# A change to a kernel

A Trainium2 kernel in Tile for eight cores. Each change is traced through the code before it is run; then its result is given, and at the end why.

## The inputs

From the reference program:

~~~python
D_MODEL = 1024
BATCH = 1
SEQ = 1024
DEPTH = 1
N_ATTN_HEADS = 8
HEAD_DIM = 64
ATTN_WIDTH = N_ATTN_HEADS * HEAD_DIM
N_CONV_GROUPS = 8
CONV_GROUP_DIM = 64
CONV_WIDTH = N_CONV_GROUPS * CONV_GROUP_DIM
CONV_KSIZE = 3
D_FF = 2816
Q_BLOCK = 128
N_SUBLAYERS = 3
N_MOD = 3
EPS = 1e-6
FFN_RES_WEIGHT = 0.5
MIX_IN_WIDTH = 3 * CONV_WIDTH + 3 * ATTN_WIDTH + 2 * D_MODEL
kernel_name = "hybrid_shortconv_stickbreaking_macaron_block"
_drawn_inputs = setup_float32
def setup_float32(seed: int = 0) -> dict:
    key = jax.random.key(0)
    ks = jax.random.split(key, 24)
    f32 = jnp.float32
    L, D = DEPTH, D_MODEL
    def nrm(k, shape, s):
        return jax.random.normal(k, shape, f32) * s
    return {
        "x": nrm(ks[0], (BATCH, SEQ, D), 1.0),
        "c": nrm(ks[1], (BATCH, D), 1.0),
        "w_ada": nrm(ks[2], (L, D, N_SUBLAYERS * N_MOD * D), 0.5 * D ** -0.5),
        "b_ada": nrm(ks[3], (L, N_SUBLAYERS * N_MOD * D), 0.02),
        "norm1_g": 1.0 + nrm(ks[4], (L, D), 0.02),
        "ffn1_w_gu": nrm(ks[5], (L, D, 2 * D_FF), D ** -0.5),
        "ffn1_w_down": nrm(ks[6], (L, D_FF, D), D_FF ** -0.5),
        "norm2_g": 1.0 + nrm(ks[7], (L, D), 0.02),
        "w_mix_in": nrm(ks[8], (L, D, MIX_IN_WIDTH), D ** -0.5),
        "b_merge": nrm(ks[9], (L, 2, D), 0.02),
        "conv_w": nrm(ks[10], (L, CONV_KSIZE, CONV_WIDTH), CONV_KSIZE ** -0.5),
        "w_conv_out": nrm(ks[11], (L, CONV_WIDTH, D), CONV_WIDTH ** -0.5),
        "w_attn_out": nrm(ks[12], (L, ATTN_WIDTH, D), ATTN_WIDTH ** -0.5),
        "w_out": nrm(ks[13], (L, D, D), D ** -0.5),
        "norm3_g": 1.0 + nrm(ks[14], (L, D), 0.02),
        "ffn2_w_gu": nrm(ks[15], (L, D, 2 * D_FF), D ** -0.5),
        "ffn2_w_down": nrm(ks[16], (L, D_FF, D), D_FF ** -0.5),
        "final_g": 1.0 + nrm(ks[17], (D,), 0.02),
    }
def setup_float32(seed=0):
    import zlib
    import numpy as np
    out = dict(_drawn_inputs(seed))
    spreads = {}
    factors = {'norm1_g': 8.0,
     'norm2_g': 7.217,
     'b_merge': 8.0,
     'norm3_g': 64.0,
     'final_g': 8.093,
     'w_attn_out': 3.04}
    for name, (base, spread) in spreads.items():
        noise = np.random.default_rng([zlib.crc32(name.encode()), seed]).standard_normal(out[name].shape)
        drawn = base * np.exp(spread * noise) if base else spread * noise
        out[name] = __import__('jax').numpy.asarray(drawn.astype(out[name].dtype))
    for name, factor in factors.items():
        out[name] = (out[name] * factor).astype(out[name].dtype)
    return out
def setup_inputs():
    return {k: jnp.asarray(v).astype(jnp.bfloat16) for k, v in setup_float32(0).items()}
~~~

## The kernel

This version passes the check below. Parts that the changes do not touch are left out, as marked.

~~~python
import concourse.bass as bass
import concourse.tile as tile
from concourse import mybir
BF = mybir.dt.bfloat16
F32 = mybir.dt.float32
ALU = mybir.AluOpType
AF = mybir.ActivationFunctionType
AX = mybir.AxisListType
GROUPS = [list(range(8))]
ALL = ("core_a", "core_b", "hbm")
P = 128
H = 64
EPS = 1e-6
HS = 2816 // 8
HT = ((0, 128), (128, 128), (256, 96))
NEG = -1.0e30
def input_shard_spec():
    return {
        "x": (None, ALL, None),
        "c": (None, ALL),
        "w_ada": (None, ALL, None),
        "ffn1_w_down": (None, ALL, None),
        "ffn2_w_down": (None, ALL, None),
    }
def kernel(tc, ins, outs):
    nc = tc.nc
# ... lines 27 to 40 stand in the diff
        tc.sbuf_pool(name="ap", bufs=1) as ap,
        tc.sbuf_pool(name="sp", bufs=3) as sp,
        tc.psum_pool(name="pb", bufs=4) as pb,
        tc.psum_pool(name="pa", bufs=2) as pa,
        tc.manual_schedule(engines={mybir.EngineType.PE, mybir.EngineType.Activation, mybir.EngineType.DVE}),
    ):
        def b1(name, shape=None, dt=F32):
            return pb.tile(shape or [P, 512], dt, name=name, tag="b1")
        def b2(name):
            return pa.tile([P, 1024], F32, name=name, tag="b2")
        craw = ap.tile([P, 1], BF, name="craw")
        load(craw[:], ins["c"][0, :].rearrange("(p o) -> p o", o=1))
        xr = ap.tile([P, 1024], BF, name="xr", tag="t0")
        load(xr[:], ins["x"][0, :, :])
        wada = wp.tile([P, 9216], BF, name="wada", tag="Wg")
        load(wada[:, 0:2048], ins["w_ada"][0, :, 0:2048])
        vec = ap.tile([P, P], BF, name="vec")
        load(vec[0:72, :], ins["b_ada"][0, :].rearrange("(j p) -> j p", p=P))
        for i, nm in enumerate(("norm1_g", "norm2_g", "norm3_g")):
            load(vec[72 + 8 * i:80 + 8 * i, :], ins[nm][0, :].rearrange("(j p) -> j p", p=P))
        load(vec[96:112, :], ins["b_merge"][0, :, :].rearrange("t (j p) -> (t j) p", p=P), eng=nc.gpsimd)
        load(vec[112:124, :], ins["conv_w"][0, :, :].rearrange("t (j p) -> (t j) p", p=P), eng=nc.gpsimd)
        fgr = ap.tile([8, P], BF, name="fgr")
        load(fgr[:], ins["final_g"][:].rearrange("(j p) -> j p", p=P), eng=nc.gpsimd)
        def load_gu(nm, tag, depth=0):
            w = wp.tile([P, 8, 2, HS], BF, name=nm + "_s", tag=tag)
            src = ins[nm][0, :, :].rearrange("(k p) (g n) -> p k g n", p=P, g=2)
            for k in range(8):
                load(w[:, k, :, :], src[:, k, :, bass.ds(pid * HS, HS)], depth)
            return w
        def load_dn(nm, tag, depth=0):
            w = wp.tile([P, 3, 1024], BF, name=nm + "_s", tag=tag)
            src = ins[nm][0, :, :]
            for t in range(2):
                load(w[:, t, :], src[t * P:(t + 1) * P, :], depth)
            load(w[0:96, 2, :], src[256:352, :], depth)
            return w
        D = 3
        wgu1 = load_gu("ffn1_w_gu", "wgu1")
        wd1 = load_dn("ffn1_w_down", "wd1", D)
        for i in range(2048, 9216, 1024):
            load(wada[:, i:i + 1024], ins["w_ada"][0, :, i:i + 1024], D)
        ident = ap.tile([P, P], BF, name="ident")
        nc.gpsimd.memset(ident[:], 0.0)
        nc.gpsimd.affine_select(out=ident[:], in_=ident[:], pattern=[[-1, P]], compare_op=ALU.not_equal,
                                fill=1.0, base=0, channel_multiplier=1)
        nhalf = ap.tile([P, 1], F32, name="nhalf")
        nc.vector.memset(nhalf[:], -0.5)
        epst = ap.tile([P, 1], F32, name="epst")
        nc.vector.memset(epst[:], EPS)
        ones = ap.tile([P, P], BF, name="ones")
        nc.vector.memset(ones[:], 1.0)
        neg1 = ap.tile([P, P], BF, name="neg1")
        nc.vector.memset(neg1[:], -1.0)
        zer = ap.tile([P, P], BF, name="zer")
        nc.vector.memset(zer[:], 0.0)
        hsel = ap.tile([P, 2], F32, name="hsel")
        nc.vector.memset(hsel[:], 0.0)
        nc.vector.memset(hsel[0:64, 0:1], 1.0)
        nc.vector.memset(hsel[64:128, 1:2], 1.0)
        hmask = ap.tile([P, 1], F32, name="hmask")
        nc.vector.tensor_copy(hmask[:], hsel[:, bass.ds(pidv % 2, 1)])
        halo = ap.tile([P, 9, 8], F32, name="halo")
        nc.vector.memset(halo[:, 0, :], 0.0)
        tri = ap.tile([P, P], BF, name="tri")
        nc.gpsimd.affine_select(out=tri[:], in_=neg1[:], pattern=[[-1, P]], compare_op=ALU.is_gt,
                                fill=0.0, base=0, channel_multiplier=1)
# ... lines 108 to 113 stand in the diff
        nc.vector.tensor_copy(chl[:, 0:1], cact[:])
        nc.vector.tensor_tensor(chl[:, 1:2], cact[:], chl[:, 0:1], ALU.subtract)
        vecT = ap.tile([P, 124], F32, name="vecT")
        mod = ap.tile([P, 72], F32, name="mod")
        def ada(lo, hi, tag):
            n = hi - lo
            ps = b1("psada" + tag)
            for j in range(lo, hi):
                nc.tensor.matmul(ps[:, 2 * (j - lo):2 * (j - lo) + 2], lhsT=wada[:, j * P:(j + 1) * P], rhs=chl[:],
                                 start=True, stop=True)
            mine = ap.tile([P, n], F32, name="mine" + tag)
            nc.vector.tensor_reduce(mine[:], ps[:, 0:2 * n].rearrange("p (n t) -> p n t", t=2), AX.X, ALU.add)
            every = ap.tile([P, 8, n], F32, name="every" + tag)
            with tc.collective(replica_groups=GROUPS, shared_outs=[every[:]], sems=1, stream="ada" + tag) as cc:
                (recv,) = cc.sems
                inc = cc.remote_dma_broadcast_einops(every[:], mine[:], remote_sem=recv, repeat="R p f -> S p R f")
                cc.wait_inc(recv, inc, acquire=[every[:]])
            return lo, hi, every
        def ada_sum(lo, hi, every):
            red = ap.tile([P, hi - lo], F32, name="red%d" % lo)
            nc.vector.tensor_reduce(red[:], every[:].rearrange("p r f -> p f r"), AX.X, ALU.add)
            nc.vector.tensor_tensor(mod[:, lo:hi], red[:], vecT[:, lo:hi], ALU.add)
        def gscale(i):
            gs = ap.tile([P, 8], F32, name="gs%d" % i)
            nc.vector.scalar_tensor_tensor(gs[:], in0=mod[:, 24 * i + 8:24 * i + 16], scalar=1.0,
                                           in1=vecT[:, 72 + 8 * i:80 + 8 * i], op0=ALU.add, op1=ALU.mult)
            return gs
        def gate_half(i):
            gh = ap.tile([P, 8], F32, name="gh%d" % i)
            nc.vector.tensor_scalar(gh[:], mod[:, 24 * i + 16:24 * i + 24], 0.5, None, ALU.mult)
            return gh
        junk = sp.tile([P, 1024], BF, name="junk", tag="w2", bufs=2)
        ssq = ap.tile([P, 1], F32, name="ssq")
        nc.scalar.activation(junk[:], xr[:], AF.Square, accum_out=ssq[:])
        ms = ap.tile([P, 1], F32, name="ms")
        nc.vector.tensor_scalar(ms[:], ssq[:], 1.0 / 1024, EPS, ALU.mult, ALU.add)
        inv1 = ap.tile([P, 1], F32, name="inv1")
        nc.gpsimd.tensor_tensor(inv1[:], ms[:], nhalf[:], ALU.pow)
        ada_a = ada(0, 16, "a")
        psv = b1("psv", [P, P], BF)
        nc.tensor.transpose(psv[:, 0:124], vec[0:124, :], ident[0:124, 0:124])
        xn = ap.tile([P, 1024], BF, name="xn", tag="t1")
# ... lines 156 to 167 stand in the diff
            nc.tensor.transpose(pst2[:, d * P:(d + 1) * P], xr[:, d * P:(d + 1) * P], ident[:])
        nc.scalar.copy(xT[:].rearrange("p a b -> p (a b)"), pst2[:])
        psf = b1("psf", [P, 8], BF)
        nc.tensor.transpose(psf[:], fgr[:], ident[0:8, 0:8])
        ada_sum(*ada_a)
# ... lines 173 to 178 stand in the diff
                incs = []
                for i in range(chunks):
                    s = slice(i * m, (i + 1) * m)
                    incs.append(cc.remote_dma_broadcast_einops(
                        dst[:, n, s, :, :], src[:, s, n * H:(n + 1) * H], remote_sem=cc.sems[i],
                        repeat="R p k f -> S p k R f"))
                for i in range(chunks):
                    cc.wait_inc(cc.sems[i], incs[i], acquire=[dst[:, n, i * m:(i + 1) * m, :, :]])
        xna = ap.tile([P, 2, 8, 8, H], BF, name="xna", tag="A2")
        for n in range(2):
            gather(xnT, xna, n, 4, "xg%d" % n)
        def mod1(n):
# ... lines 191 to 197 stand in the diff
            return slice(n * H, (n + 1) * H)
        def cols(v, m, f):
            return v.unsqueeze(2).broadcast_to([P, m, f])
        def gate_up(u, wgu, hT, n, t, hook=None):
            h0, hn = HT[t]
            pg, pu = b1("pg"), b1("pu")
            for g, ps in ((0, pg), (1, pu)):
                for k in range(8):
                    nc.tensor.matmul(ps[0:hn, :], lhsT=wgu[:, k, g, h0:h0 + hn],
                                     rhs=u[:, n, k, :, :].rearrange("p r f -> p (r f)"), start=k == 0, stop=k == 7)
                if g == 0 and hook is not None:
                    hook()
# ... lines 210 to 216 stand in the diff
                    pd = b1("pd")
                    for t, (h0, hn) in enumerate(HT):
                        nc.tensor.matmul(pd[:], lhsT=wd[0:hn, t, d * P:(d + 1) * P], rhs=hT[0:hn, t, n, :],
# ... lines 220 to 238 stand in the diff
            f = rs.stop - rs.start
            t = sp.tile([P, 8, f], F32, name="hn", tag="w2", bufs=2)
            nc.vector.tensor_tensor(t[:], h[:, :, rs], cols(gs[:], 8, f), ALU.mult)
            return t
        def inverse_rms(sq, inv, rs, after=None):
            f = rs.stop - rs.start
            pss = b1("pss")
            for d in range(8):
                nc.tensor.matmul(pss[:, 0:f], lhsT=ones[:], rhs=sq[:, d, :], start=d == 0, stop=d == 7)
            rt = sp.tile([P, H], F32, name="rt", tag="rt", bufs=2)
            nc.scalar.activation(rt[:, 0:f], pss[:, 0:f], AF.Sqrt, scale=1.0 / 1024, bias=epst[:])
            if after is not None:
                table(after, rt[:, 0:1])
            nc.vector.reciprocal(inv[:, rs], rt[:, 0:f])
        def modulated(n, t, inv, i, u, m=4):
            for c in range(0, 8, m):
                w = sp.tile([P, m, H], F32, name="mw", tag="ccs", bufs=2)
                nc.vector.tensor_tensor(w[:], t[:, c:c + m, :], inv[:, rows(n)].unsqueeze(1).broadcast_to([P, m, H]), ALU.mult)
                nc.vector.tensor_tensor(u[:, c:c + m, rows(n)], w[:], cols(mod[:, 24 * i + c:24 * i + c + m], m, H), ALU.add)
        h1 = ap.tile([P, 8, P], F32, name="h1", tag="hA")
        u2 = ap.tile([P, 8, P], BF, name="u2", tag="umod")
        inv2 = ap.tile([P, P], F32, name="inv2")
        hT1 = ap.tile([P, 3, 2, 512], BF, name="hT1", tag="hT")
        recv1 = ap.tile([P, 2, 8, 8, H], BF, name="recv1", tag="A4")
        mod1(0)
        for t in range(2):
            gate_up(xna, wgu1, hT1, 0, t)
        mod1(1)
# ... lines 267 to 285 stand in the diff
            load(wcv[:, k, :], wmi[:, k, 0:1536], D)
        wqk = wp.tile([P, 8, 1024], BF, name="wqk", tag="Wqkv_a")
        for k in range(8):
            load(wqk[:, k, :], wmi[:, k, 1536:2560], D)
        wv = wp.tile([P, 8, 512], BF, name="wv", tag="Wqkv_b")
        for k in range(0, 8, 2):
            load(wv[:, k:k + 2, :], wmi[:, k:k + 2, 2560:3072], D)
# ... lines 293 to 311 stand in the diff
                                 rhs=ident[0:124, bias + c:bias + c + 1].broadcast_to([124, H]), start=True, stop=False)
            for k in range(8):
                nc.tensor.matmul(ps[:, c, :], lhsT=w[:, k, c0 + c * P:c0 + (c + 1) * P],
                                 rhs=u2[:, k, rows(n)], start=bias is None and k == 0, stop=k == 7)
        vc = ap.tile([P, 4, P + 2], F32, name="vc")
        cbs = ap.tile([P, 4, P], F32, name="cbs")
        def conv_in(n):
            pcc = b1("pcc", [P, 8, H])
            for c in range(8):
                column(pcc, wcv, 512, c, n)
            ccs = sp.tile([P, 4, H], F32, name="ccs", tag="ccs", bufs=2)
            nc.scalar.copy(ccs[:], pcc[:, 0:4, :])
            pcb = b1("pcb", [P, 4, H])
            for c in range(4):
                column(pcb, wcv, 0, c, n)
            nc.scalar.copy(cbs[:, :, rows(n)], pcb[:])
            return lambda: nc.vector.tensor_tensor(vc[:, :, 2 + n * H:2 + (n + 1) * H], pcc[:, 4:8, :], ccs[:], ALU.mult)
        th = ap.tile([P, 16, P], F32, name="th")
        def gate_steps(n):
            for g in range(2):
                pgt = b1("pgt", [P, 8, H])
                for c in range(8):
                    column(pgt, wgt, g * 1024, c, n, bias=96 + 8 * g)
                    if c == 7:
                        nc.scalar.copy(th[:, 8 * g:8 * g + 8, rows(n)], pgt[:])
                    yield
        def gate_tanh(n):
# ... lines 339 to 353 stand in the diff
        next(qk0)
        sq = new_sq()
        residual(1, recv1, h1, xT, gh1, sq, range(8))
        hs = scaled(h1, gs2, rows(1))
        vc0()
        inverse_rms(sq, inv2, rows(1), AF.Softplus)
        next(qk0)
        modulated(1, hs, inv2, 1, u2)
        next(qk0)
        for _ in qk_in(1):
            pass
        pv = b1("pv")
# ... lines 366 to 372 stand in the diff
        with tc.collective(replica_groups=GROUPS, shared_outs=[qt[:], kt[:], vh[:]], sems=3, stream="qkv") as cc:
            incs = []
            for i, (dst, src) in enumerate(((kt, qks[:, 1, :, :, :]), (qt, qks[:, 0, :, :, :]), (vh, vs[:]))):
                s = src.rearrange("p c t f -> p (c t) f") if i < 2 else src
# ... lines 377 to 382 stand in the diff
        with tc.collective(replica_groups=GROUPS, shared_outs=[halo[:, 1:9, :]], sems=1, stream="halo") as cc:
            i0 = cc.remote_dma_broadcast_einops(halo[:, 1:9, :], hal[:].rearrange("p a b -> p (a b)"),
                                                remote_sem=cc.sems[0], repeat="R p f -> S p R f")
            cc.wait_inc(cc.sems[0], i0, acquire=[halo[:, 1:9, :]])
        qf = qt[:].rearrange("p r f -> p (r f)")
        kz = ap.tile([P, 1024], BF, name="kz", tag="t2")
        nc.vector.tensor_scalar(kz[:], kt[:].rearrange("p r f -> p (r f)"), hmask[:, 0:1], None, ALU.mult)
        vv = ap.tile([P, 8, 2, 64], BF, name="vv")
        for i in range(2):
            nc.vector.tensor_copy(vv[:, :, i, :], vh[:])
        def banks(lo):
            return [(a, b) for a, b in ((lo, 512), (max(lo, 512), 1024)) if a < b]
        def segs(lo):
            return [(lo, lo + P)] + banks(lo + P)
        tris = ap.tile([P, 8192], BF, name="tris", tag="A4")
        spo = [sum(1024 - i * P for i in range(j)) - j * P for j in range(8)]
        sao = [4608 + sum(896 - i * P for i in range(j)) - (j + 1) * P for j in range(7)]
        att = wp.tile([P, 4608 + 4 * 1024], BF, name="att", tag="Wconv")
        def spt(j, a, b):
            return tris[:, spo[j] + a:spo[j] + b]
        def sall(j, a, b):
            return tris[:, sao[j] + a:sao[j] + b]
        def dt(j, a, b):
            return att[:, spo[j] + a:spo[j] + b]
        fill = (x for n in range(2) for x in gate_steps(n))
        for j in range(7, -1, -1):
            lo = j * P
            ps = b2("pz")
            for a, b in segs(lo):
                diag = a == lo
                nc.tensor.matmul(ps[:, a:b], lhsT=kz[:, lo:lo + P], rhs=qf[:, a:b], start=True, stop=not diag)
                if diag:
                    nc.tensor.matmul(ps[:, a:b], lhsT=ident[:], rhs=maskn[:], start=False, stop=True)
            spf = sp.tile([P, 1024], F32, name="spf", tag="spf", bufs=2)
            nc.scalar.activation(spf[:, lo:1024], ps[:, lo:1024], AF.Softplus, scale=0.125)
            nc.vector.scalar_tensor_tensor(dt(j, lo, 1024), in0=ps[:, lo:1024], scalar=0.125, in1=spf[:, lo:1024],
                                           op0=ALU.mult, op1=ALU.subtract)
            nc.gpsimd.tensor_copy(spt(j, lo, 1024), spf[:, lo:1024])
            if j > 0:
                nc.vector.tensor_copy(sall(j - 1, lo, lo + P), spt(j, lo, lo + P))
                if j < 7:
                    nc.vector.tensor_tensor(sall(j - 1, lo + P, 1024), sall(j, lo + P, 1024), spt(j, lo + P, 1024), ALU.add)
# ... lines 425 to 429 left out
        po = [b1("po0"), b1("po1")]
        for n in range(2):
            nc.tensor.matmul(po[n][:], lhsT=zer[:], rhs=qf[:, n * 512:(n + 1) * 512], start=True, stop=False)
        def exponent(j):
            lo = j * P
            ps = b2("pe")
            for a, b in segs(lo):
                nc.tensor.matmul(ps[:, a:b], lhsT=ident[:], rhs=dt(j, a, b), start=True, stop=False)
                if a > lo:
                    nc.tensor.matmul(ps[:, a:b], lhsT=neg1[:], rhs=sall(j, a, b), start=False, stop=False)
                nc.tensor.matmul(ps[:, a:b], lhsT=tri[:], rhs=spt(j, a, b), start=False, stop=True)
            at = att[:, 4608 + (j % 4) * 1024:5632 + (j % 4) * 1024]
            nc.scalar.activation(at[:, lo:1024], ps[:, lo:1024], AF.Exp)
# ... lines 443 to 448 left out
        at = exponent(7)
# ... lines 450 to 455 left out
        nc.vector.tensor_copy(vc[:, :, 0:2], halo[:, bass.ds(pidv, 1), :].rearrange("p o (a b) -> p (o a) b", a=4))
        yc = ap.tile([P, 4, P], BF, name="yc")
        for a in range(4):
            t0 = sp.tile([P, P], F32, name="cv", tag="ccs", bufs=2)
            nc.vector.tensor_scalar(t0[:], vc[:, a, 0:P], vecT[:, 112 + a:113 + a], None, ALU.mult)
            for i in range(1, 3):
                nc.vector.scalar_tensor_tensor(t0[:], in0=vc[:, a, i:P + i], scalar=vecT[:, 112 + 4 * i + a:113 + 4 * i + a],
                                               in1=t0[:], op0=ALU.mult, op1=ALU.add)
            nc.vector.tensor_tensor(yc[:, a, :], cbs[:, a, :], t0[:], ALU.mult)
        def outproj(w, y, n, d0, name):
            ps = b1(name, [P, 4, H])
            for d in range(4):
                for k in range(4):
                    nc.tensor.matmul(ps[:, d, :], lhsT=w[:, k, (d0 + d) * P:(d0 + d + 1) * P], rhs=y[:, k, rows(n)],
                                     start=k == 0, stop=k == 3)
            return ps
        def gated(g, d0, ps, n):
            t = th[:, 8 * g + d0:8 * g + d0 + 4, rows(n)]
            nc.vector.scalar_tensor_tensor(t, in0=t, scalar=1.0, in1=ps[:], op0=ALU.add, op1=ALU.mult)
        def conv_out(n):
            for d0 in (0, 4):
                gated(0, d0, outproj(wco, yc, n, d0, "pya"), n)
        weighted(0, at)
        os_ = ap.tile([P, 8, P], BF, name="os_", tag="t2")
        of = os_[:].rearrange("p a b -> p (a b)")
        nc.scalar.copy(of[:, 0:512], po[0][:])
        nc.vector.tensor_copy(of[:, 512:1024], po[1][:])
        og = ap.tile([P, 8, P], BF, name="og", tag="t0")
        with tc.collective(replica_groups=GROUPS, shared_outs=[og[:]], sems=1, stream="og") as cc:
            i0 = cc.remote_dma_broadcast_einops(og[:], os_[:], remote_sem=cc.sems[0], rearrange="R p S f -> S p R f")
            cc.wait_inc(cc.sems[0], i0, acquire=[og[:]])
        og2 = ap.tile([P, 4, P], BF, name="og2")
        ogv = og[:].rearrange("p (a t) f -> p a t f", t=2)
        conv_out(0)
        nc.vector.tensor_copy(og2[0:64, :, :], ogv[0:64, :, 0, :])
        nc.vector.tensor_copy(og2[64:128, :, :], ogv[64:128, :, 1, :])
        conv_out(1)
        h2 = ap.tile([P, 8, P], F32, name="h2", tag="hB")
        inv3 = ap.tile([P, P], F32, name="inv3")
        u3 = ap.tile([P, 8, P], BF, name="u3", tag="t0")
        u3a = wp.tile([P, 2, 8, 8, H], BF, name="u3a", tag="Wconv")
        mg = ap.tile([P, 8, P], BF, name="mg", tag="t1")
        def merged(n, d0):
            gated(1, d0, outproj(wao, og2, n, d0, "pyb"), n)
            nc.vector.tensor_tensor(mg[:, d0:d0 + 4, rows(n)], th[:, d0:d0 + 4, rows(n)], th[:, 8 + d0:12 + d0, rows(n)], ALU.add)
        hs = [sp.tile([P, 8, H], F32, name="hn", tag="w2", bufs=2) for n in range(2)]
        sqs = [new_sq() for n in range(2)]
        def mixed(n, d0):
            pw = b1("pw", [P, 4, H])
            for d in range(d0, d0 + 4):
# ... lines 506 to 532 stand in the diff
        inv4 = ap.tile([P, P], F32, name="inv4")
        oT = ap.tile([P, 8, P], BF, name="oT", tag="t2")
        oall = [wp.tile([H, 8, 1024], BF, name="oall0", tag="Wg"), wp.tile([32, 8, 1024], BF, name="oall1", tag="Wconv"),
                wp.tile([32, 8, 1024], BF, name="oall2", tag="Wqkv_a")]
        outv = outs[0][0, :, :].rearrange("(r p) d -> p r d", p=P)
        def write_out(i, hf, rs):
# ... lines 539 to 550 stand in the diff
                nc.sync.dma_start(out=outv[rs], in_=oall[i][:])
            return send
        def down4(q, name, between):
            rv = recv2[:, 1, :, :, :].rearrange("p d r f -> p (d r f)")[:, q * 2048:(q + 1) * 2048]
            rv = rv.rearrange("p (c r e f) -> p c r e f", c=4, r=8, e=2)
            with tc.collective(replica_groups=GROUPS, shared_outs=[rv], sems=4, stream=name) as cc:
                incs = []
                for c in range(4):
                    pd = b1("pd")
                    for e in range(2):
                        d = 2 * c + e
                        for t, (h0, hn) in enumerate(HT):
                            nc.tensor.matmul(pd[:, e * 256:(e + 1) * 256], lhsT=wd2[0:hn, t, d * P:(d + 1) * P],
                                             rhs=hT2[0:hn, t, 1, :].rearrange("p (r f) -> p r f", f=H)[:, :, q * 32:(q + 1) * 32],
                                             start=t == 0, stop=t == 2)
                    part = sp.tile([P, 8, 2, 32], BF, name="part", tag="part", bufs=8)
                    nc.scalar.copy(part[:], pd[:].rearrange("p (e r f) -> p r e f", e=2, r=8))
                    incs.append(cc.remote_dma_broadcast_einops(
                        rv[:, c, :, :, :], part[:], remote_sem=cc.sems[c], rearrange="R p S e f -> S p R e f"))
                    between(c)
                for c in range(4):
                    cc.wait_inc(cc.sems[c], incs[c], acquire=[rv[:, c, :, :, :]])
            return rv
        def reduce4(q, rv, c, sq):
            ys = b1("ys", [P, 2, 32])
            rs = slice(H + q * 32, H + (q + 1) * 32)
            for r in range(8):
                nc.tensor.matmul(ys[:].rearrange("p a b -> p (a b)"), lhsT=ident[:], rhs=rv[:, c, r, :, :].rearrange("p e f -> p (e f)"),
                                 start=r == 0, stop=r == 7)
            for e in range(2):
                d = 2 * c + e
                nc.vector.scalar_tensor_tensor(h3[:, d, rs], in0=ys[:, e, :], scalar=gh3[:, d:d + 1],
                                               in1=h2[:, d, rs], op0=ALU.mult, op1=ALU.add)
            nc.scalar.activation(sq[:, 2 * c:2 * c + 2, :], h3[:, 2 * c:2 * c + 2, rs], AF.Square)
        def norm3_rest():
            inverse_rms(sqs[1], inv3, rows(1), AF.Silu)
            modulated(1, hs[1], inv3, 2, u3)
            gather(u3, u3a, 1, 4, "ug1")
        gate_up(u3a, wgu2, hT2, 0, 0, norm3_rest)
        gate_up(u3a, wgu2, hT2, 0, 1)
# ... lines 591 to 613 stand in the diff
~~~

## The check

Each version is built for the chip and then run in the instruction-level simulator with its race detector on. The run must end, and the outputs must be finite and agree with the reference within bounds. A version can fail by a data race, a semaphore race, a deadlock, NaN or inf, wrong values, a read of memory that it has not written, or a refusal by the build. The simulator fills memory that was never written with NaN and refuses most reads of bytes that still belong to an earlier tile. Tile gives a tile its slot at its first write; tiles of one tag take their slots in the order in which the code first writes them, while other ready work may be reordered; a deadlock over slots is found when the kernel is built. The race detector takes semaphore waits and drains, with what follows from them, as order. Queue order serves between TensorE's matmuls and transposes, except in the row-tile case below; on another engine it does not order a compute instruction's write after an earlier compute instruction's read, whatever the distance. It also counts as data races, when nothing orders them, two engines on one PSUM bank and 32-partition quadrant, reads included; two matmuls from different row tiles of one tiling mode into one bank and quadrant; and two Pool instructions in which different Q7 cores both read or both write the same 16 partitions, the cores being counted from each operand's start partition. A wait on an engine's compute instruction covers its earlier compute instructions. Most reads of SBUF or PSUM bytes last written under another tensor's name are refused, padding included.

## Change 1, to the kernel above

~~~diff
--- before.py
+++ after.py
@@ -27,14 +27,17 @@
     pid = nc.sync.partition_id()
     pidv = nc.vector.partition_id()
     paced = []
-    def load(out, in_, depth=0, eng=None):
+    def load(out, in_, depth=0, eng=None, after=None):
         i = (eng or nc.sync).dma_start(out=out, in_=in_)
+        prev = [after] if after is not None else []
         if depth:
             if len(paced) >= depth:
-                tc.add_manual_dep(i.ins, paced[-depth].ins.name,
-                                  mybir.DependencyInfo(mybir.DependencyClass.Sync, mybir.DependencyReason.DATA),
-                                  reason="pace weight loads")
+                prev.append(paced[-depth])
             paced.append(i)
+        for p in prev:
+            tc.add_manual_dep(i.ins, p.ins.name,
+                              mybir.DependencyInfo(mybir.DependencyClass.Sync, mybir.DependencyReason.DATA),
+                              reason="pace weight loads")
         return i
     with (
         tc.sbuf_pool(name="wp", bufs=1) as wp,
@@ -108,6 +111,11 @@
         maskn = ap.tile([P, P], BF, name="maskn")
         nc.gpsimd.affine_select(out=maskn[:], in_=zer[:], pattern=[[1, P]], compare_op=ALU.is_gt,
                                 fill=NEG, base=0, channel_multiplier=-1)
+        scr = ap.tile([P, 1], F32, name="scr")
+        def warm(n, src):
+            ps = b1("warm")
+            for i in range(n):
+                nc.tensor.matmul(ps[:], lhsT=zer[:], rhs=src, start=True, stop=True)
         cact = ap.tile([P, 1], F32, name="cact")
         nc.scalar.activation(cact[:], craw[:], AF.Silu)
         chl = ap.tile([P, 2], BF, name="chl")
@@ -156,12 +164,12 @@
         nc.vector.tensor_scalar(xn[:], xr[:], inv1[:, 0:1], None, ALU.mult)
         nc.vector.tensor_copy(vecT[:], psv[:, 0:124])
         xnT = ap.tile([P, 8, P], BF, name="xnT", tag="t2")
-        pst = b1("pst", [P, 1024], BF)
-        for d in range(8):
-            nc.tensor.transpose(pst[:, d * P:(d + 1) * P], xn[:, d * P:(d + 1) * P], ident[:])
         xnf = xnT[:].rearrange("p a b -> p (a b)")
-        nc.vector.tensor_copy(xnf[:, 0:512], pst[:, 0:512])
-        nc.scalar.copy(xnf[:, 512:1024], pst[:, 512:1024])
+        for c in range(2):
+            pst = b1("pst", [P, 512], BF)
+            for d in range(4):
+                nc.tensor.transpose(pst[:, d * P:(d + 1) * P], xn[:, (4 * c + d) * P:(4 * c + d + 1) * P], ident[:])
+            (nc.vector.tensor_copy, nc.scalar.copy)[c](xnf[:, c * 512:(c + 1) * 512], pst[:])
         xT = ap.tile([P, 8, P], BF, name="xT")
         pst2 = b1("pst2", [P, 1024], BF)
         for d in range(8):
@@ -173,6 +181,7 @@
         gs1 = gscale(0)
         fgT = ap.tile([P, 8], F32, name="fgT")
         nc.vector.tensor_copy(fgT[:], psf[:])
+        warm(8, xn[:, 0:512])
         def gather(src, dst, n, chunks, name):
             m = 8 // chunks
             with tc.collective(replica_groups=GROUPS, shared_outs=[dst[:, n, :, :, :]], sems=chunks, stream=name) as cc:
@@ -191,7 +200,6 @@
             for k in range(8):
                 v = xna[:, n, k, :, :].rearrange("p r f -> p (r f)")
                 nc.vector.tensor_scalar(v, v, gs1[:, k:k + 1], mod[:, k:k + 1], ALU.mult, ALU.add)
-        scr = ap.tile([P, 1], F32, name="scr")
         def table(func, after):
             nc.scalar.activation(scr[0:after.shape[0], :], after, func, scale=0.0, bias=epst[0:after.shape[0], :])
         def rows(n):
@@ -210,7 +218,8 @@
             sg = sp.tile([P, 512], F32, name="sg", tag="spf", bufs=2)
             nc.scalar.activation(sg[0:hn, :], pg[0:hn, :], AF.Silu)
             nc.vector.tensor_tensor(hT[0:hn, t, n, :], pu[0:hn, :], sg[0:hn, :], ALU.mult)
-        def down(hT, wd, recv, n, name):
+        def down(hT, wd, recv, n, name, hooks={}):
+            copies = []
             with tc.collective(replica_groups=GROUPS, shared_outs=[recv[:, n, :, :, :]], sems=8, stream=name) as cc:
                 incs = []
                 for d in range(8):
@@ -220,19 +229,28 @@
                                          start=t == 0, stop=t == 2)
                     part = sp.tile([P, 8, H], BF, name="part", tag="part", bufs=8)
                     pf = part[:].rearrange("p a b -> p (a b)")
-                    nc.scalar.copy(pf, pd[:])
+                    copies.append(nc.scalar.copy(pf, pd[:]))
                     incs.append(cc.remote_dma_broadcast_einops(
                         recv[:, n, d, :, :], part[:], remote_sem=cc.sems[d], rearrange="R p S f -> S p R f"))
+                    if d in hooks:
+                        hooks[d]()
                 for d in range(8):
                     cc.wait_inc(cc.sems[d], incs[d], acquire=[recv[:, n, d, :, :]])
+            return copies
         def residual(n, recv, h, hprev, gh, sq, ds):
-            for d in ds:
-                ysum = sp.tile([P, H], F32, name="ysum", tag="ysum", bufs=2)
-                nc.vector.tensor_reduce(ysum[:], recv[:, n, d, :, :].rearrange("p r f -> p f r"), AX.X, ALU.add)
+            def add(d, ysum):
                 nc.vector.scalar_tensor_tensor(h[:, d, rows(n)], in0=ysum[:], scalar=gh[:, d:d + 1],
                                                in1=hprev[:, d, rows(n)], op0=ALU.mult, op1=ALU.add)
                 if d % 2:
                     nc.scalar.activation(sq[:, d - 1:d + 1, :], h[:, d - 1:d + 1, rows(n)], AF.Square)
+            last = None
+            for d in ds:
+                ysum = sp.tile([P, H], F32, name="ysum", tag="ysum", bufs=2)
+                nc.vector.tensor_reduce(ysum[:], recv[:, n, d, :, :].rearrange("p r f -> p f r"), AX.X, ALU.add)
+                if last is not None:
+                    add(*last)
+                last = (d, ysum)
+            add(*last)
         def new_sq():
             return sp.tile([P, 8, H], BF, name="sq", tag="sq", bufs=2)
         def scaled(h, gs, rs):
@@ -267,19 +285,20 @@
         gate_up(xna, wgu1, hT1, 0, 2)
         ada_b = ada(16, 72, "b")
         down(hT1, wd1, recv1, 0, "d10")
-        gate_up(xna, wgu1, hT1, 1, 0)
         ada_sum(*ada_b)
         gh1, gh2, gh3 = gate_half(0), gate_half(1), gate_half(2)
         gs2, gs3 = gscale(1), gscale(2)
         sq = new_sq()
         residual(0, recv1, h1, xT, gh1, sq, range(0, 4))
+        gate_up(xna, wgu1, hT1, 1, 0)
+        residual(0, recv1, h1, xT, gh1, sq, range(4, 8))
         gate_up(xna, wgu1, hT1, 1, 1)
-        residual(0, recv1, h1, xT, gh1, sq, range(4, 8))
         hs = scaled(h1, gs2, rows(0))
         gate_up(xna, wgu1, hT1, 1, 2)
-        inverse_rms(sq, inv2, rows(0))
-        modulated(0, hs, inv2, 1, u2)
-        down(hT1, wd1, recv1, 1, "d11")
+        def norm2_first():
+            inverse_rms(sq, inv2, rows(0))
+            modulated(0, hs, inv2, 1, u2)
+        copies = down(hT1, wd1, recv1, 1, "d11", {2: norm2_first})
         wmi = ins["w_mix_in"][0, :, :].rearrange("(k p) n -> p k n", p=P)
         wcv = wp.tile([P, 8, 1536], BF, name="wcv", tag="Wconv")
         for k in range(8):
@@ -293,19 +312,8 @@
         wgt = wp.tile([P, 8, 2048], BF, name="wgt", tag="Wg")
         for g in range(2):
             for k in range(8):
-                load(wgt[:, k, g * 1024:(g + 1) * 1024], wmi[:, k, 3072 + g * 1024:4096 + g * 1024], D)
-        woo = ap.tile([P, 2, 4, 1024], BF, name="woo", tag="A2")
-        wco, wao = woo[:, 0, :, :], woo[:, 1, :, :]
-        for w, nm in ((wco, "w_conv_out"), (wao, "w_attn_out")):
-            src = ins[nm][0, :, :].rearrange("(k p) n -> p k n", p=P)
-            for k in range(4):
-                load(w[:, k, :], src[:, k, :], D)
-        wout = [wp.tile([P, 4, 1024], BF, name="wout0", tag="wgu1"), wp.tile([P, 4, 1024], BF, name="wout1", tag="wd1")]
-        src = ins["w_out"][0, :, :].rearrange("(k p) n -> p k n", p=P)
-        for k in range(8):
-            load(wout[k // 4][:, k % 4, :], src[:, k, :], D)
-        wgu2 = load_gu("ffn2_w_gu", "Wqkv_a", D)
-        wd2 = load_dn("ffn2_w_down", "Wqkv_b", D)
+                load(wgt[:, k, g * 1024:(g + 1) * 1024], wmi[:, k, 3072 + g * 1024:4096 + g * 1024], D,
+                     after=copies[6] if (g, k) == (0, 3) else None)
         def column(ps, w, c0, c, n, bias=None):
             if bias is not None:
                 nc.tensor.matmul(ps[:, c, :], lhsT=vec[0:124, :],
@@ -339,15 +347,13 @@
             nc.scalar.activation(th[:, :, rows(n)], th[:, :, rows(n)], AF.Tanh, scale=0.5)
         qks = ap.tile([P, 2, 4, 2, P], BF, name="qks", tag="hB")
         def qk_in(n):
-            pqk = b1("pqk", [P, 8, H])
-            v = pqk[:].rearrange("p (g c) f -> p g c f", g=2)
+            ps = [b1("pqk", [P, 4, H]) for g in range(2)]
             for g in (1, 0):
                 for c in range(4):
-                    column(pqk, wqk, 0, 4 * g + c, n)
+                    column(ps[g], wqk, 512 * g, c, n)
                 yield
-            for t in range(2):
-                nc.scalar.copy(qks[:, 1, :, t, rows(n)], v[:, 1, :, :])
-                nc.vector.tensor_copy(qks[:, 0, :, t, rows(n)], v[:, 0, :, :])
+            nc.scalar.copy(qks[:, 1, :, :, rows(n)], ps[1][:].unsqueeze(2).broadcast_to([P, 4, 2, H]))
+            nc.vector.tensor_copy(qks[:, 0, :, :, rows(n)], ps[0][:].unsqueeze(2).broadcast_to([P, 4, 2, H]))
             yield
         vc0 = conv_in(0)
         qk0 = qk_in(0)
@@ -366,7 +372,7 @@
         for k in range(8):
             nc.tensor.matmul(pv[:], lhsT=u2[:, k, :], rhs=wv[:, k, :], start=k == 0, stop=k == 7)
         vs = ap.tile([P, 8, 64], BF, name="vs")
-        nc.vector.tensor_copy(vs[:].rearrange("p a b -> p (a b)"), pv[:])
+        vsc = nc.vector.tensor_copy(vs[:].rearrange("p a b -> p (a b)"), pv[:])
         qt = ap.tile([P, 8, P], BF, name="qt", tag="t0")
         kt = ap.tile([P, 8, P], BF, name="kt", tag="t1")
         vh = ap.tile([P, 8, 64], BF, name="vh")
@@ -377,6 +383,18 @@
                 incs.append(cc.remote_dma_broadcast_einops(dst[:], s, remote_sem=cc.sems[i], rearrange="R p S f -> S p R f"))
             for i, dst in enumerate((kt, qt, vh)):
                 cc.wait_inc(cc.sems[i], incs[i], acquire=[dst[:]])
+        woo = ap.tile([P, 2, 4, 1024], BF, name="woo", tag="A2")
+        wco, wao = woo[:, 0, :, :], woo[:, 1, :, :]
+        for w, nm in ((wco, "w_conv_out"), (wao, "w_attn_out")):
+            src = ins[nm][0, :, :].rearrange("(k p) n -> p k n", p=P)
+            for k in range(4):
+                load(w[:, k, :], src[:, k, :], D, after=vsc if (nm, k) == ("w_conv_out", 0) else None)
+        wout = [wp.tile([P, 4, 1024], BF, name="wout0", tag="wgu1"), wp.tile([P, 4, 1024], BF, name="wout1", tag="wd1")]
+        src = ins["w_out"][0, :, :].rearrange("(k p) n -> p k n", p=P)
+        for k in range(8):
+            load(wout[k // 4][:, k % 4, :], src[:, k, :], D)
+        wgu2 = load_gu("ffn2_w_gu", "Wqkv_a", D)
+        wd2 = load_dn("ffn2_w_down", "Wqkv_b", D)
         conv_in(1)()
         hal = ap.tile([P, 4, 2], F32, name="hal")
         nc.vector.tensor_copy(hal[:], vc[:, :, P:P + 2])
@@ -506,27 +524,31 @@
                 for k in range(8):
                     nc.tensor.matmul(pw[:, d - d0, :], lhsT=wout[k // 4][:, k % 4, d * P:(d + 1) * P],
                                      rhs=mg[:, k, rows(n)], start=k == 0, stop=k == 7)
+            hd = h2[:, d0:d0 + 4, rows(n)]
             def rest():
                 w = sp.tile([P, 4, H], F32, name="rw", tag="ccs", bufs=2)
-                hd = h2[:, d0:d0 + 4, rows(n)]
                 nc.vector.tensor_tensor(w[:], pw[:], cols(gh2[:, d0:d0 + 4], 4, H), ALU.mult)
                 nc.vector.tensor_tensor(hd, w[:], h1[:, d0:d0 + 4, rows(n)], ALU.add)
                 nc.scalar.activation(sqs[n][:, d0:d0 + 4, :], hd, AF.Square)
+            def scale():
                 nc.vector.tensor_tensor(hs[n][:, d0:d0 + 4, :], hd, cols(gs3[:, d0:d0 + 4], 4, H), ALU.mult)
-            return rest
+            return rest, scale
         for n in range(2):
             for d0 in (0, 4):
                 merged(n, d0)
         table(AF.Sqrt, mg[:, 0, 0:1])
-        mixed(0, 0)()
-        mixed(0, 4)()
-        r0 = mixed(1, 0)
+        ms = [mixed(0, 0), mixed(0, 4)]
+        for i in (0, 1):
+            for f in ms:
+                f[i]()
+        ms = [mixed(1, 0), mixed(1, 4)]
         inverse_rms(sqs[0], inv3, rows(0))
-        r1 = mixed(1, 4)
         modulated(0, hs[0], inv3, 2, u3)
         gather(u3, u3a, 0, 4, "ug0")
-        r0()
-        r1()
+        for i in (0, 1):
+            for f in ms:
+                f[i]()
+        warm(9, mg[:, 0:4, :].rearrange("p a b -> p (a b)"))
         hT2 = ap.tile([P, 3, 2, 512], BF, name="hT2", tag="hT")
         recv2 = ap.tile([P, 2, 8, 8, H], BF, name="recv2", tag="A4")
         h3 = ap.tile([P, 8, P], F32, name="h3", tag="hA")
@@ -539,12 +561,12 @@
             f = rs.stop - rs.start
             nc.vector.tensor_tensor(oT[:, :, rs], hf[:], inv4[:, rs].unsqueeze(1).broadcast_to([P, 8, f]), ALU.mult)
             def send():
-                pt = b1("pt", [P, 1024], BF)
-                for d in range(8):
-                    nc.tensor.transpose(pt[0:f, d * P:(d + 1) * P], oT[:, d, rs], ident[:])
                 orow = sp.tile([H, 1024], BF, name="orow", tag="w2", bufs=2)
-                nc.vector.tensor_copy(orow[0:f, 0:512], pt[0:f, 0:512])
-                nc.scalar.copy(orow[0:f, 512:1024], pt[0:f, 512:1024])
+                for c in range(2):
+                    pt = b1("pt", [P, 512], BF)
+                    for d in range(4):
+                        nc.tensor.transpose(pt[0:f, d * P:(d + 1) * P], oT[:, 4 * c + d, rs], ident[:])
+                    (nc.vector.tensor_copy, nc.scalar.copy)[c](orow[0:f, c * 512:(c + 1) * 512], pt[0:f, :])
                 with tc.collective(replica_groups=GROUPS, shared_outs=[oall[i][:]], sems=1, stream="out%d" % i) as cc:
                     i0 = cc.remote_dma_broadcast_einops(oall[i][:], orow[0:f, :], remote_sem=cc.sems[0], repeat="R p f -> S p R f")
                     cc.wait_inc(cc.sems[0], i0, acquire=[oall[i][:]])
@@ -591,23 +613,30 @@
         gate_up(u3a, wgu2, hT2, 0, 2)
         down(hT2, wd2, recv2, 0, "d20")
         sq = new_sq()
-        residual(0, recv2, h3, h2, gh3, sq, range(0, 4))
+        residual(0, recv2, h3, h2, gh3, sq, range(0, 8))
+        hf = scaled(h3, fgT, rows(0))
         gate_up(u3a, wgu2, hT2, 1, 0)
-        residual(0, recv2, h3, h2, gh3, sq, range(4, 8))
-        hf = scaled(h3, fgT, rows(0))
-        gate_up(u3a, wgu2, hT2, 1, 1)
         inverse_rms(sq, inv4, rows(0), AF.Silu)
         emit0 = write_out(0, hf, rows(0))
-        gate_up(u3a, wgu2, hT2, 1, 2, emit0)
+        gate_up(u3a, wgu2, hT2, 1, 1, emit0)
+        gate_up(u3a, wgu2, hT2, 1, 2)
         table(AF.Sqrt, hT2[0:96, 2, 1, 0:1])
         sq4 = [sp.tile([P, 8, 32], BF, name="sq4", tag="sq", bufs=2) for q in range(2)]
         ra = down4(0, "d21a", lambda c: None)
-        rb = down4(1, "d21b", lambda c: reduce4(0, ra, c, sq4[0]))
-        for q, rv in ((0, ra), (1, rb)):
-            rs = slice(H + q * 32, H + (q + 1) * 32)
-            if q:
-                for c in range(4):
-                    reduce4(1, rb, c, sq4[1])
-            hf = scaled(h3, fgT, rs)
-            inverse_rms(sq4[q], inv4, rs)
-            write_out(1 + q, hf, rs)()
+        qrs = [slice(H + q * 32, H + (q + 1) * 32) for q in range(2)]
+        def first_reduce(c):
+            for x in ((0,), (1, 2), (3,), ())[c]:
+                reduce4(0, ra, x, sq4[0])
+            if c == 3:
+                inverse_rms(sq4[0], inv4, qrs[0])
+        rb = down4(1, "d21b", first_reduce)
+        hf = scaled(h3, fgT, qrs[0])
+        send = write_out(1, hf, qrs[0])
+        reduce4(1, rb, 0, sq4[1])
+        reduce4(1, rb, 1, sq4[1])
+        send()
+        reduce4(1, rb, 2, sq4[1])
+        reduce4(1, rb, 3, sq4[1])
+        hf = scaled(h3, fgT, qrs[1])
+        inverse_rms(sq4[1], inv4, qrs[1])
+        write_out(2, hf, qrs[1])()
~~~

### Trace

1. Hunks in order.
- `load` gains `after` and collects up to two predecessors.
- `scr` moves up. `warm` is new: one `b1` bank, n matmuls, never read.
- `pst` becomes two `[P, 512]` BF tiles, and `warm(8, ...)` follows.
- `down` gains hooks and returns its copies. `residual` runs one step ahead over `ysum` (2 slots).
- Around d10/d11, `gate_up` calls move and `norm2_first` becomes a hook at d=2.
- `wgt` load (0,3) waits on `copies[6]`. The `woo`, `wout`, `wgu2` and `wd2` loads move after the qkv collective, the first one with `after=vsc`.
- `qk_in` uses two `pqk` tiles and broadcast copies.
- `mixed` returns two functions, and `warm(9, ...)` follows.
- `send` uses two `pt` tiles. The tail reorders residual, emit0, `reduce4` and sends.

2. `load`: can a dependency close a cycle? `prev` holds `after` and `paced[-depth]`, taken before `paced.append(i)`, so both are earlier instructions. `copies[6]` is the ACT copy of d=6 in d11; it needs matmuls over `wd1` and `hT1`, and a `part` slot freed by d10's send. It needs no `wgt` byte. `vsc` needs `pv`, hence `wv` and `u2`, both written earlier. Every edge points backward in the code.

3. Moved loads: who reads them first? `woo` is read in `outproj`, `wout` in `mixed`, `wgu2` in `gate_up(u3a, ...)`, `wd2` in d20: all below the new place. Between the old and new places stand `conv_in(0)`, `qk_in` and `pv`, which use `wcv`, `wqk`, `wv`. Slots: `wgu2` takes `Wqkv_a` after `wqk`, whose last read, `qk_in(1)`, now precedes it; `wd2` follows `wv`, last read by `pv`; `woo` follows `xna`, last read by `gate_up(..., 1, 2)`. The slot waits are satisfiable.

4. First `b1` run, 4 banks. PE order: psada(0), psv(1), pst(2), pst(3), pst2, psf, warm. pst2 needs psada free: the `mine` reduce precedes on DVE. psf needs psv free: `vecT` precedes on DVE. warm needs a bank freed by the first `xnf` copy on DVE or the second on ACT, both earlier. `fgT` waits behind `ada_sum`, but only psf hangs on it. No queue loops here.

5. `warm` operands: `zer` is `[P, P]` BF, memset whole. `xn[:, 0:512]` was written whole by the `tensor_scalar`, and `mg[:, 0:4, :]` by the four `merged` calls; each gives 512 columns, one fp32 bank. Eight or nine writes to one bank are TensorE against TensorE with one row tile, and queue order serves. Nobody reads the zeros. The following user of the bank opens with `start=True`, which the Trainium skill's PSUM page says clears bits across the bank and overwrites its output. Stale accumulation cannot enter.

6. The two `pst` tiles: DVE copies the first, ACT the second, in separate banks. Each holds four 128-column transposes, even and aligned. Indices: c=0 uses xn blocks 0..3, c=1 uses 4..7, landing in `xnf[:, 0:512]` and `[512:1024]`.

7. `residual` by hand, range(0,8): d=0 writes ysum slot 0; d=1 writes slot 1, then add(0); d=2 needs slot 0, whose last reader add(0) is already issued; d=7 writes slot 1 after add(5), then add(6), and the final `add(*last)` does 7. Square at odd d covers d-1 and d, both then written. For range(0,4), add(3) closes inside the call. No element is skipped.

8. The d=2 hook: does `norm2_first` see the right `hs` and `sq`? It runs inside the `down` call, before either name is rebound at `residual(1, ...)`. Both residual halves precede it, so `sq` is full. It takes `pss` beside `pd` tiles; `pd` 0..2 are released by ACT copies already issued. `u2` rows 0 is read only later by `conv_in(0)`. `gate_up(..., 1, 0)` now follows the residual, and ACT squares wait on d10, whose sends come from earlier copies on every core.

9. `qk_in`: `column(ps[g], wqk, 512 * g, c, n)` reads columns 512g+128c, equal to the former 4g+c blocks. Output `qks[:, 1, :, :, rows(n)]` is [P,4,2,64], steps 256,128,1; input broadcasts the middle dim with step 0. Three free dims, as in the `part` copy of `down4`. ACT reads ps[1], DVE ps[0], in different banks. Banks live: pcc, pcb, ps[1], pss; then ps[0] takes pcb's, freed by the `cbs` copy. `vc0()` frees pcc before `qk_in(1)`. Four suffice.

10. `mixed`: pw(0,0), pw(0,4), then both rests, then both scales. pw(1,0), pw(1,4), pss follow: at most three held, the n=0 pair freed by earlier DVE reads. po0 and po1 were copied to `os_` long before. `hd` is bound per call, and `scale` follows `rest`, so h2 is written before it is read. `hs[1]` is complete before `norm3_rest`. Rebinding `ms` touches no later reader of the old tile.

11. emit0 in `gate_up(..., 1, 1)`: pg is held, then pt, pt, then pu: four banks. Could an older tile block pu? gate_up(1,0)'s pg and pu are released by Silu and the multiply, pss by Sqrt, all issued earlier, and the pts by their copies. `orow` takes `w2` after hs[1], read in `norm3_rest`; hf0 took the other slot. oall0 lies on `Wg`, `wgt` being finished by then.

12. Tail: `first_reduce` runs 0; 1,2; 3; none, then `inverse_rms(sq4[0], ...)`: all eight `sq4[0]` blocks and h3 rows 64..95 are written first. `scaled` and `write_out(1)` follow. At c=1, pd and two ys are held, each freed by issued reads. `reduce4(1, rb, 0..3)` precedes the second `inverse_rms`. oall1 on `Wconv` waits for `u3a`, last read in `gate_up(..., 1, 2)`; oall2 waits for `wgu2` likewise. `oT[:, 4 * c + d, rs]` covers d 0..7, and both halves of `orow` are written before the send. Part of `write_out` is not printed; its call order is kept.

13. Weighing: the riskiest new accesses are four live `b1` banks around emit0 and the late-waiting loads. The first closes on the copies issued before pu, the second on edges that only point backward. No fault was met; a pass is forecast.

Verdict before the run: it passes the check (chance of passing: 88 in 100).

### Result

The version passed the check.

## Why change 1 passed

A near version deadlocked:

~~~text
concourse.bass_interp.DeadlockException: Deadlock detected!
Tile og_1683 (needed by I-1685, InstRemoteDMABroadcastHostgenTriggerAnt from kernel.py::504) is waiting for a slot of tag 't0' of pool 'ap' (bufs=1); all of that tag's slots are held by qt_1042.
Tile qks_742 (needed by I-961, InstTensorCopy from kernel.py::357) is waiting for a slot of tag 'hB' of pool 'ap' (bufs=1); all of that tag's slots are held by wrm_180.
Tile pv_1031 (needed by I-1032, InstMatmult from kernel.py::375) is waiting for a slot of tag 'b1' of pool 'pb' (bufs=4); all of that tag's slots are held by pqk_844, pqk_845, pqk_963, pqk_964.
[cut]
~~~

From that version to this one:

~~~diff
--- before.py
+++ after.py
@@ -113,10 +113,8 @@
                                 fill=NEG, base=0, channel_multiplier=-1)
         scr = ap.tile([P, 1], F32, name="scr")
-        wrm = ap.tile([P, 512], BF, name="wrm", tag="hB")
-        nc.vector.memset(wrm[:], 0.0)
-        def warm(n):
+        def warm(n, src):
             ps = b1("warm")
             for i in range(n):
-                nc.tensor.matmul(ps[:], lhsT=wrm[:, 0:P], rhs=wrm[:], start=True, stop=True)
+                nc.tensor.matmul(ps[:], lhsT=zer[:], rhs=src, start=True, stop=True)
         cact = ap.tile([P, 1], F32, name="cact")
         nc.scalar.activation(cact[:], craw[:], AF.Silu)
@@ -184,5 +182,5 @@
         fgT = ap.tile([P, 8], F32, name="fgT")
         nc.vector.tensor_copy(fgT[:], psf[:])
-        warm(8)
+        warm(8, xn[:, 0:512])
         def gather(src, dst, n, chunks, name):
             m = 8 // chunks
@@ -551,5 +549,5 @@
             for f in ms:
                 f[i]()
-        warm(9)
+        warm(9, mg[:, 0:4, :].rearrange("p a b -> p (a b)"))
         hT2 = ap.tile([P, 3, 2, 512], BF, name="hT2", tag="hT")
         recv2 = ap.tile([P, 2, 8, 8, H], BF, name="recv2", tag="A4")
~~~

The riskiest place is the lifetime of what `warm` reads, because it is called twice, far apart. The deciding rule is in the code and the message: a tagged tile with `bufs=1` keeps its slot until its last access, read or write, and the next tile of that tag waits.

In the near version `wrm` had `tag="hB"`, and `warm(9)` read it after the `mixed` calls. `qks` and `h2` carry the same tag and are first written before that. The message says so: `qks_742` waits for `hB`, "held by wrm_180". The `qks` copies could not run, so `pqk_844`, `pqk_845`, `pqk_963` and `pqk_964` kept all four `b1` banks and `pv_1031` waited. `qt_1042` then likely kept `t0` from `og_1683`. The last read of `wrm` came later in the code than these, with PE under `tc.manual_schedule`, so it could not release the slot.

Here `lhsT=zer[:]` reads a tile with no shared tag. The moving operands have tag `t1`: `warm(8, xn[:, 0:512])` precedes the first write of `kt`, and `warm(9, mg[:, 0:4, :]...)` reads `mg`, with no later `t1` tile among the printed lines. Neither call keeps a slot past its successor. The results are never read, and later groups in that bank open with `start=True`.

On a chip. No chip run of this version is shown, and a pass in the simulator leaves that open.

The trace in hindsight. The forecast was right. Step 12 is false where it says that part of `write_out` is not printed: the kernel listing and the hunk at old line 539 together print it whole. Step 5 is loose on `mg[:, 0:4, :]`: only the two `merged` calls with `d0 = 0` write it, which still covers it. Step 5 came closest to deciding it: it showed `xn[:, 0:512]` and `mg[:, 0:4, :]` are written before they are read and that nobody reads the zeros. It did not ask which tags those tiles hold or who wants the slots next, the point the near version broke on; step 13 instead names the `b1` banks around emit0 and the late-waiting loads as the riskiest. Steps 2, 3, 7, 11 and 12 checked SBUF slot lifetimes, but only for `part`, the loaded weights, `ysum`, `orow`, `hf` and the output tiles. The pass settles the doubts about bank counts in steps 4, 9, 10 and 11 and about dependency cycles in step 2.

To carry over. When a change adds a helper that reads a tile at two distant points, check the tile's tag: with `bufs=1` and the reading engine under `tc.manual_schedule`, its last read must come before the first write of the next tile of that tag, or, where work written ahead of that read on its engine needs that write, the write and what needs it wait for ever.
